# A change to a kernel

A Trainium2 kernel in Tile. Each change is traced through the code before it is run; then its result is given, and at the end why.

## The inputs

From the reference program:

~~~python
D_MODEL = 1024
BATCH = 1
SEQ = 1024
DEPTH = 2
CTX_LEN = 256
GRID_W = 64
D_MIX = D_MODEL
EPS = 1e-6
A_HEADS = 4
A_DK = 128
A_DV = 128
A_QK_WIDTH = A_HEADS * A_DK
A_WIDTH = A_HEADS * A_DV
A_CONV = 5
A_CHUNK = 64
B_HEADS = 4
B_NOPE = 64
B_ROPE = 32
B_V = 64
B_Q_LORA = 192
B_KV_LORA = 128
B_WIDTH = B_HEADS * B_V
B_QBLOCK = 128
ROPE_THETA = 10000.0
C_WIDTH = D_MIX - A_WIDTH - B_WIDTH
C_CONV = 3
IN_SIZES = (A_QK_WIDTH, A_QK_WIDTH, A_WIDTH, A_WIDTH, 2 * A_HEADS, 2 * A_HEADS,
            B_Q_LORA, B_KV_LORA + B_ROPE, B_WIDTH,
            C_WIDTH, C_WIDTH, C_WIDTH, C_WIDTH)
N_IN = sum(IN_SIZES)
kernel_name = "hybrid_parallel_heads_dit_block"
F32 = jnp.float32
_drawn_inputs = setup_inputs
def setup_inputs(seed: int = 0) -> dict:
    key = jax.random.key(seed)
    ks = jax.random.split(key, 20)
    nrm = lambda k, shape, s: jax.random.normal(k, shape, F32) * s
    x = nrm(ks[0], (BATCH, SEQ, D_MODEL), 1.0)
    c = nrm(ks[1], (BATCH, D_MODEL), 1.0)
    ctx = nrm(ks[2], (BATCH, CTX_LEN, D_MODEL), 1.0)
    c_ctx = nrm(ks[3], (D_MODEL,), 1.0)
    w_ada = nrm(ks[4], (DEPTH, D_MODEL, 3 * D_MODEL), 0.5 * D_MODEL ** -0.5)
    b_ada = nrm(ks[5], (DEPTH, 3 * D_MODEL), 0.02)
    norm_g = 1.0 + nrm(ks[6], (DEPTH, D_MODEL), 0.1)
    w_in = nrm(ks[7], (DEPTH, D_MODEL, N_IN), D_MODEL ** -0.5)
    gdn_conv = nrm(ks[8], (DEPTH, A_CONV, 2 * A_QK_WIDTH + A_WIDTH), A_CONV ** -0.5)
    gdn_a_log = jnp.log(jax.random.uniform(ks[9], (DEPTH, 2, A_HEADS), F32, 1.0, 16.0))
    dt = jnp.exp(jax.random.uniform(ks[10], (DEPTH, 2, A_HEADS), F32, math.log(1e-3), math.log(1e-1)))
    gdn_dt_bias = dt + jnp.log(-jnp.expm1(-dt))
    gdn_norm_g = 1.0 + nrm(ks[11], (DEPTH, A_DV), 0.1)
    mla_q_norm_g = 1.0 + nrm(ks[12], (DEPTH, B_Q_LORA), 0.1)
    mla_w_qb = nrm(ks[13], (DEPTH, B_Q_LORA, B_HEADS * (B_NOPE + B_ROPE)), B_Q_LORA ** -0.5)
    mla_kv_norm_g = 1.0 + nrm(ks[14], (DEPTH, B_KV_LORA), 0.1)
    mla_w_kvb = nrm(ks[15], (DEPTH, B_KV_LORA, B_HEADS * (B_NOPE + B_V)), B_KV_LORA ** -0.5)
    conv_w = nrm(ks[16], (DEPTH, C_CONV, C_WIDTH), C_CONV ** -0.5)
    w_out = nrm(ks[17], (DEPTH, D_MIX, D_MODEL), D_MIX ** -0.5)
    final_norm_g = 1.0 + nrm(ks[18], (D_MODEL,), 0.1)
    return {"x": x, "c": c, "ctx": ctx, "c_ctx": c_ctx, "w_ada": w_ada, "b_ada": b_ada,
            "norm_g": norm_g, "w_in": w_in, "gdn_conv": gdn_conv, "gdn_a_log": gdn_a_log,
            "gdn_dt_bias": gdn_dt_bias, "gdn_norm_g": gdn_norm_g, "mla_q_norm_g": mla_q_norm_g,
            "mla_w_qb": mla_w_qb, "mla_kv_norm_g": mla_kv_norm_g, "mla_w_kvb": mla_w_kvb,
            "conv_w": conv_w, "w_out": w_out, "final_norm_g": final_norm_g}
def setup_inputs(seed=0):
    import zlib
    import numpy as np
    out = dict(_drawn_inputs(seed))
    spreads = {}
    factors = {'ctx': 4.294,
     'c_ctx': 5.896,
     'gdn_norm_g': 2.864,
     'mla_q_norm_g': 8.0,
     'mla_w_qb': 4.418,
     'mla_kv_norm_g': 8.0}
    for name, (base, spread) in spreads.items():
        noise = np.random.default_rng([zlib.crc32(name.encode()), seed]).standard_normal(out[name].shape)
        drawn = base * np.exp(spread * noise) if base else spread * noise
        out[name] = __import__('jax').numpy.asarray(drawn.astype(out[name].dtype))
    for name, factor in factors.items():
        out[name] = (out[name] * factor).astype(out[name].dtype)
    return out
~~~

## The kernel

This version passes the check below. Parts that the changes do not touch are left out, as marked.

~~~python
from contextlib import ExitStack
import concourse.bass as bass
import concourse.tile as tile
from concourse import mybir
from concourse._compat import with_exitstack
F32 = mybir.dt.float32
F32R = mybir.dt.float32r
ACTF = mybir.ActivationFunctionType
ALU = mybir.AluOpType
AX = mybir.AxisListType
D = 1024
KD = 8
NT = 10
NX = 8
TOK = 1280
# ... lines 16 to 22 stand in the diff
@with_exitstack
def kernel_body(
    ctx: ExitStack,
    tc: tile.TileContext,
    x: bass.AP,
# ... lines 28 to 31 left out
    b_ada: bass.AP,
# ... lines 33 to 45 left out
    cst_in: bass.AP,
    out: bass.AP,
    dbg=None,
):
    nc = tc.nc
    DEPTH = w_ada.shape[0]
# ... lines 52 to 58 stand in the diff
        return sb.tile(shape, dtype, tag=name, name=name, bufs=1)
    def bank():
        return ps.tile([128, 512], F32, tag="b", name="bank", bufs=8)
    def dram(shape, name):
        return dr.tile(shape, F32, tag=name, name=name, bufs=1)
    def dump(name, ap):
        if dbg is not None and name in dbg:
            nc.sync.dma_start(out=dbg[name], in_=ap)
    V, A, P, T, S = nc.vector, nc.scalar, nc.gpsimd, nc.tensor, nc.sync
    def bc(ap, n):
        return ap.unsqueeze(2).to_broadcast([ap.shape[0], ap.shape[1], n])
    def split(raw, hi, lo):
        A.activation(out=hi, in_=raw, func=ACTF.Copy)
        V.tensor_tensor(out=lo, in0=raw, in1=hi.bitcast(F32), op=ALU.subtract)
    def copy_a(out, in_):
        A.activation(out=out, in_=in_, func=ACTF.Copy)
    def mm3(outp, pairs):
        n = len(pairs)
        for q, (lh, rh) in enumerate(pairs):
            T.matmul(outp, lhsT=lh, rhs=rh, start=q == 0, stop=q == n - 1)
    class Sched:
# ... lines 80 to 82 left out
        def add(self, *gens):
            for g in gens:
                self.lanes.append([self.now, g])
        def pool(self, gens, width):
            it = iter(gens)
            def worker():
                for g in it:
                    yield from g
            self.add(*[worker() for _ in range(width)])
        def tick(self, dt):
            self.now += dt
            for lane in list(self.lanes):
                if lane[0] <= self.now:
                    d = next(lane[1], self)
                    if d is self:
                        self.lanes.remove(lane)
                    else:
                        lane[0] = self.now + (3.0 if d is None else d)
        def until(self, cond):
            n = 0
            while not cond():
                self.tick(1.0)
                n += 1
                assert n < 3000
    sch = Sched()
    class Flags(dict):
        def put(self, key, delay=0.0):
# ... lines 110 to 126 stand in the diff
    cx_d = dram([2, 128, TOK], "cx_d")
    bx_d = dram([128, NT, 2, 128], "bx_d")
    mla_d = dram([NT, 128, 352], "mla_d")
    kt_d = dram([NT, 128, 4, 128], "kt_d")
# ... lines 131 to 136 left out
    xs_d = dram([NT, 128, D], "xs_d")
# ... lines 138 to 140 left out
    csl = const([128, KD, 32], "csl")
    gt = {nm: const([128, NT, 8], nm) for nm in ("beta", "gc", "negeg", "bco", "bd", "gtot")}
    beta, gc, negeg, bco, bd, gtot = (gt[k] for k in ("beta", "gc", "negeg", "bco", "bd", "gtot"))
    ab = const([128, NT, 16], "ab")
    ssk = const([128, 4, NT], "ssk")
    ssq = const([128, 4, NT], "ssq")
    rki = const([128, 4, NT], "rki")
    s_1 = const([128, 4, NT], "s_1")
# ... lines 149 to 158 stand in the diff
        S.dma_start(out=rows[68:74], in_=conv_w[l].rearrange("t (b p) -> (t b) p", p=128))
        S.dma_start(out=rows[74:75], in_=gdn_norm_g[l:l + 1])
# ... lines 161 to 172 stand in the diff
            self.pc = None
        def load(self, third, q, k4, wa):
            c0 = third * 1024 + 256 * q
            S.dma_start(out=wa, in_=w_ada[self.l, 512 * k4:512 * k4 + 512, c0:c0 + wa.shape[2]].rearrange("(k p) f -> p k f", p=128))
        def mm(self, k4, wa):
            if k4 == 0:
                self.pm = bank()
# ... lines 180 to 214 stand in the diff
                wa = st([128, 4, 256], "P4", name="wa")
# ... lines 216 to 227 stand in the diff
        return x[0, i * 128:(i + 1) * 128, :] if i < NX else ctx_in[0, (i - NX) * 128:(i - NX + 1) * 128, :]
    def alloc_h(g):
        n = GROUPS[g][1]
        if g < 2:
            return tuple(st([128, KD, n], "B16", F32R, name=f"h_{w}") for w in ("hi", "lo"))
        hc = st([128, 2, KD, n], "B16", F32R, name="h_c")
# ... lines 234 to 236 left out
    def load_x(l, i):
        xt = st([128, D], "T5", name="xt")
        S.dma_start(out=xt, in_=x_src(l, i))
        return xt
    def x_norm(xt, dst=None):
        s2 = st([128, 1], "st", name="s2")
        jk = st([128, D], "P4", name="jk")
        A.activation(out=jk, in_=xt, func=ACTF.Square, accum_out=s2)
        P.tensor_scalar(s2, s2, 1.0 / D, EPS, ALU.mult, ALU.add)
        P.tensor_tensor(s2, s2, nhalf[:, 0:1], ALU.pow)
        dst = jk if dst is None else dst
        V.tensor_scalar(dst, xt, s2, None, ALU.mult)
        return dst
    def h_tile(l, i, xn, h):
        y = LY[l]
        t = 1 if i >= NX else 0
        off = i * 128 - GROUPS[grp(i)][0]
        for q in range(2):
            pt = bank()
            for k in range(4):
                T.transpose(pt[:, k * 128:(k + 1) * 128], xn[:, (4 * q + k) * 128:(4 * q + k + 1) * 128], ident)
            hm = st([128, 4, 128], "P2", name="hm")
            for k in range(4):
                kk = 4 * q + k
                A.activation(out=hm[:, k], in_=pt[:, k * 128:(k + 1) * 128], func=ACTF.Identity,
                             scale=y["A2"][:, t, kk:kk + 1], bias=y["B2"][:, t, kk:kk + 1])
# ... lines 263 to 265 left out
            yield 1.0
    pc = bank()
    T.transpose(pc[:, 0:16], crow, ident[0:16, 0:16])
    A.activation(out=csl[:, :, 0:2].rearrange("p k t -> p t k"),
# ... lines 270 to 290 stand in the diff
        S.dma_start(out=wr, in_=w_in[l, :, c0:c0 + 128].rearrange("(k p) f -> p k f", p=128))
        return wr
    def split_w(wr):
        w = st([128, 2, KD, 128], "W8", F32R, name="w")
        split(wr, w[:, 0], w[:, 1])
        return w
    for l in range(DEPTH):
        last = l == DEPTH - 1
        n_act = NX if last else NT
        col = LY[l]["col"]
        S.dma_start(out=dtb[:, 0], in_=gdn_dt_bias[l].rearrange("a b -> (a b)").partition_broadcast(128))
        S.dma_start(out=dtb[:, 1], in_=gdn_a_log[l].rearrange("a b -> (a b)").partition_broadcast(128))
        wm, wmf = [], Flags()
        def load_mla():
            wm.extend(st([128, KD, N_AB], "B16", F32R, name=f"wm_{w}") for w in ("hi", "lo"))
            def get(k2):
                wr = st([128, 2, N_AB], "P4", name="wr")
                S.dma_start(out=wr, in_=w_in[l, 256 * k2:256 * k2 + 256, O_AB:O_AB + N_AB].rearrange("(k p) f -> p k f", p=128))
                return wr
            raws = [get(0), get(1)]
            for k2 in range(4):
                yield 2.0
                kk = slice(2 * k2, 2 * k2 + 2)
                split(raws.pop(0), wm[0][:, kk], wm[1][:, kk])
                if k2 < 2:
                    raws.append(get(k2 + 2))
            wmf.put(0)
# ... lines 318 to 328 left out
        def mla_tile(i):
            off = i * 128 - GROUPS[grp(i)][0]
            h_hi, h_lo = hg[grp(i)]
            pm = bank()
# ... lines 333 to 335 left out
            ml = st([128, 352], "P2", name="ml")
# ... lines 337 to 354 left out
        def gates_():
            A.activation(out=beta, in_=ab[:, :, 0:8], func=ACTF.Exp, scale=-1.0)
            V.tensor_scalar(beta, beta, 1.0, None, ALU.add)
            V.reciprocal(out=beta, in_=beta)
            av = st([128, NT, 8], "sm", name="av")
            e = st([128, NT, 8], "sm", name="e")
            V.tensor_tensor(out=av, in0=ab[:, :, 8:16], in1=dtb[:, 0:1].to_broadcast([128, NT, 8]), op=ALU.add)
            V.tensor_scalar(e, av, -1.0, None, ALU.mult)
            V.tensor_tensor(out=e, in0=e, in1=av, op=ALU.min)
            A.activation(out=e, in_=e, func=ACTF.Exp)
            eal = st([128, 8], "st", name="eal")
            A.activation(out=eal, in_=dtb[:, 1], func=ACTF.Exp)
            zz = st([128, NT, 8], "sm", name="zz")
            V.tensor_scalar(zz, e, 2.0, None, ALU.add)
            V.reciprocal(out=zz, in_=zz)
            V.tensor_tensor(out=zz, in0=zz, in1=e, op=ALU.mult)
            z2 = st([128, NT, 8], "sm", name="z2")
            V.tensor_tensor(out=z2, in0=zz, in1=zz, op=ALU.mult)
            V.tensor_scalar(e, z2, 2.0 / 17, 2.0 / 15, ALU.mult, ALU.add)
            for q in (13, 11, 9, 7, 5, 3, 1):
                V.tensor_tensor(out=e, in0=e, in1=z2, op=ALU.mult)
                V.tensor_scalar(e, e, 2.0 / q, None, ALU.add)
            V.tensor_tensor(out=e, in0=e, in1=zz, op=ALU.mult)
            V.scalar_tensor_tensor(out=e, in0=av, scalar=0.0, in1=e, op0=ALU.max, op1=ALU.add)
            V.scalar_tensor_tensor(out=e, in0=e, scalar=-1.0, in1=eal.unsqueeze(1).to_broadcast([128, NT, 8]),
                                   op0=ALU.mult, op1=ALU.mult)
            yield 12.0
            pg = bank()
            pg3 = pg[:, 0:160].rearrange("p (w i f) -> p w i f", w=2, i=NT)
            T.matmul(pg3[:, 0, :, 0:4], lhsT=cst[:, C_UP:C_UP + 128], rhs=e[:, :, 0:4], start=True, stop=True)
            T.matmul(pg3[:, 0, :, 4:8], lhsT=cst[:, C_LO:C_LO + 128], rhs=e[:, :, 4:8], start=True, stop=True)
            T.matmul(pg3[:, 1], lhsT=cst[:, C_ONE:C_ONE + 128], rhs=e, start=True, stop=True)
            V.tensor_copy(out=gc, in_=pg3[:, 0])
            A.activation(out=gtot, in_=pg3[:, 1], func=ACTF.Exp)
            V.tensor_tensor(out=bd, in0=pg3[:, 1], in1=gc, op=ALU.subtract)
            A.activation(out=bd, in_=bd, func=ACTF.Exp)
            eg = st([128, NT, 8], "sm", name="eg")
            A.activation(out=eg, in_=gc, func=ACTF.Exp)
            V.tensor_scalar(negeg, eg, -1.0, None, ALU.mult)
            yield
            to_rows(gc.rearrange("p a b -> p (a b)"), 0)
            to_rows(eg.rearrange("p a b -> p (a b)"), 1)
        def segs(n_tok):
            return [s for s in SEGS if s[0] < n_tok]
        def parts(n_tok):
            return [(g, t0, n, 2 + t0 if g < 2 else 1030) for g, (t0, n) in enumerate(GROUPS) if t0 < n_tok]
        class Block:
# ... lines 402 to 408 left out
            def mm(self, g):
                t0, n = GROUPS[g]
                pb = bank()
                for q, (wi, hi) in enumerate(((0, 0), (0, 1), (1, 0))):
                    for k in range(KD):
                        T.matmul(pb[:, 0:n], lhsT=self.w[:, wi, k, :], rhs=hg[g][hi][:, k, :], start=q + k == 0, stop=q == 2 and k == KD - 1)
                    sch.tick(0.0034 * n)
                self.ps[g] = pb
# ... lines 417 to 433 left out
        def conv_block(nm, h):
            n_tok = 1024 if (last and nm == "q") else TOK
# ... lines 436 to 459 left out
            def post1(b):
                sg = None
                if nm != "q":
                    sg = st([128, NT, 128], "T5", name="sg")
                ss = ssk if nm == "k" else ssq
                jk = st([128, 128], "h5", name="jk2") if nm != "v" else None
                for g, t0, n, _ in parts(n_tok):
                    pt = bank()
                    i0, m = t0 // 128, n // 128
                    for i in range(m):
                        T.transpose(pt[:, i * 128:(i + 1) * 128], src(i0 + i), ident)
                    p3 = pt[:, 0:n].rearrange("p (i d) -> p i d", i=m)
                    if nm == "v":
                        V.tensor_tensor(out=sg[:, i0:i0 + m], in0=p3, in1=bc(rki[:, h, i0:i0 + m], 128), op=ALU.mult)
                        continue
                    for i in range(m):
                        A.activation(out=jk, in_=pt[:, i * 128:(i + 1) * 128], func=ACTF.Square, accum_out=ss[:, h, i0 + i:i0 + i + 1])
                    if nm == "k":
                        V.tensor_copy(out=sg[:, i0:i0 + m], in_=p3)
                if nm == "k":
                    S.dma_start(out=kt_d[:, :, h, :].rearrange("i p d -> p i d"), in_=sg)
                    P.tensor_scalar(rki[:, h, :], ss[:, h, :], 1.0, EPS, ALU.mult, ALU.add)
                    P.tensor_tensor(rki[:, h, :], rki[:, h, :], half[:, 0:NT], ALU.pow)
                if nm == "v":
                    S.dma_start(out=vr_d[:, :, h, :].rearrange("i p d -> p i d"), in_=sg)
                if nm == "k" and h == 3:
                    r2 = st([128, 4, NT], "h5", name="r2")
                    V.tensor_scalar(r2, ssk, EPS, None, ALU.add)
                    V.reciprocal(out=r2, in_=r2)
                    for d in range(2):
                        V.tensor_tensor(out=bco[:, :, 4 * d:4 * d + 4], in0=beta[:, :, 4 * d:4 * d + 4],
                                        in1=r2.rearrange("p h i -> p i h"), op=ALU.mult)
                    V.tensor_tensor(out=bd, in0=bd, in1=bco, op=ALU.mult)
                    def bco_rows():
                        bt = st([128, 2, NT, 4], "h5", name="bt")
# ... lines 495 to 506 stand in the diff
        def z_block(base, j, dst):
            hold = {}
            def post_g(b, g):
                t0, n = GROUPS[g]
                if "z" not in hold:
                    hold["z"] = st([128, TOK], "T5", name="zs")
                A.activation(out=hold["z"][:, t0:t0 + n], in_=b.ps[g][:, 0:n], func=ACTF.Silu)
                if t0 + n == n_tok_a:
                    S.dma_start(out=dst[j, :, 0:n_tok_a], in_=hold["z"][:, 0:n_tok_a])
            def post0(b):
                for g, _, _, _ in parts(n_tok_a):
# ... lines 518 to 522 left out
        def c_block(j, part):
            hi = 1026 if last else 1286
            def post0(b):
                pr = parts(n_tok_a)
# ... lines 527 to 549 left out
        prepped, based, merged = Flags(), Flags(), Flags()
        def prep(i):
# ... lines 552 to 569 left out
            for bk in range(4):
                r = slice(32 * bk, 32 * bk + 32)
                P.tensor_copy(out=dg[r], in_=M[r, :, r])
            S.dma_start(out=mb_d[i].rearrange("h p c -> p h c"), in_=dg)
            prepped.put(i, 5.0)
        def prep_q(i):
            E = st([128, 4, 128], "P2", name="Eq")
            S.dma_start(out=E, in_=e_d[i])
            yield
            gcb = st([128, 8, 128], "P4", name="gcb")
            P.affine_select(out=gcb[:, 0:4], in_=E, pattern=[[0, 4], [1, 128]], base=0, channel_multiplier=-1,
                            compare_op=ALU.is_ge, fill=0.0)
            P.affine_select(out=gcb[:, 4:8], in_=E, pattern=[[0, 4], [-1, 128]], base=0, channel_multiplier=1,
                            compare_op=ALU.is_ge, fill=0.0)
            yield
            pq = bank()
            q3 = pq.rearrange("p (h f) -> p h f", h=4)
            for h in range(4):
                T.matmul(q3[:, h, :], lhsT=kq("k", h, i), rhs=kq("q", h, i), start=True, stop=True)
            for d in range(2):
# ... lines 590 to 596 stand in the diff
            bb = st([128, 32], "st", name="bb")
            for d in range(2):
                p0 = slice(64 * d, 64 * d + 64)
                S.dma_start(out=Mb[p0].rearrange("p a b -> p (a b)"),
                            in_=mb_d[i0:i0 + 4].rearrange("i h (b r) c -> (i h b) (r c)", b=4))
                S.dma_start(out=bb[p0], in_=row_d[2, 40 * d + 4 * i0:40 * d + 4 * i0 + 16, :].rearrange("q (b c) -> (q b) c", b=4))
            yield 4.0
            L = st([128, 32, 32], "T5", name="L")
            V.tensor_tensor(out=L[0:64], in0=Mb[0:64], in1=bc(bb[0:64], 32), op=ALU.mult)
            V.tensor_tensor(out=L[64:128], in0=Mb[64:128].rearrange("p a b -> p b a"),
                            in1=bb[64:128].unsqueeze(1).to_broadcast([64, 32, 32]), op=ALU.mult)
            N = Mb
            V.memset(N, 0.0)
            V.memset(N.rearrange("p a b -> p (a b)")[:, 0:1024:33], 1.0)
            yield
            for k in range(31, 0, -1):
                w = 32 - k
                pr = st([128, 256], "sm", name="pr")
# ... lines 615 to 622 stand in the diff
            based.put(bt, 4.0)
        def merge(i, bt, tl):
            while not based.ok(bt):
                yield 1.0
            M = st([128, 4, 128], "P2", name="Mm")
            S.dma_start(out=M, in_=mm_d[i])
            tt = st([128, 1152], "T5", name="tt")
# ... lines 630 to 632 left out
            N = st([128, 2, 4, 128], "P4", name="N")
            P.memset(N, 0.0)
# ... lines 635 to 637 left out
            for bk in range(4):
                r = slice(32 * bk, 32 * bk + 32)
                P.tensor_copy(out=N[r, :, :, r], in_=nd[r])
            V.transpose(tt[:, 256:512], tt[:, 0:256])
            P.memset(nt6, 0.0)
# ... lines 643 to 675 left out
            for h in range(4):
                for d in range(2):
                    a, e = 64 * d, 64 * (1 - d)
                    T.matmul(z23[e:e + 64, h, :], lhsT=M[a:a + 64, h, e:e + 64], rhs=nt6[a:a + 64, h, :],
                             start=True, stop=True, tile_position=(a, e))
            A.activation(out=Z2, in_=z23, func=ACTF.Copy, scale=-1.0)
            yield
            n23 = bank()[:, 0:256].rearrange("p (h c) -> p h c", h=4)
            for h in range(4):
                for d in range(2):
                    a, e = 64 * d, 64 * (1 - d)
                    T.matmul(n23[a:a + 64, h, :], lhsT=Z2[e:e + 64, h, :], rhs=N[e:e + 64, d, h, e:e + 64],
                             start=True, stop=True, tile_position=(e, a))
            for d in range(2):
                a, e = 64 * d, 64 * (1 - d)
                copy_a(N[a:a + 64, d, :, e:e + 64], n23[a:a + 64])
            S.dma_start(out=nn_d[i], in_=N)
            merged.put(i, 3.0)
        batches = ((6, 7, 8, 9), (0, 1, 2, 3), (4, 5))
        merges = [merge(i, bt, i - (6, 0, 2)[bt]) for bt in range(3) for i in batches[bt]]
        def run_blocks(blocks, hooks):
            n = len(blocks)
            for q in range(n):
# ... lines 699 to 706 stand in the diff
                    blocks[q + 3].load()
# ... lines 708 to 717 stand in the diff
            wq_r = st([128, 2, 384], "P4", name="wq_r")
            S.dma_start(out=wq_r[:, 0], in_=mla_w_qb[l, 0:128, :])
            S.dma_start(out=wq_r[0:64, 1], in_=mla_w_qb[l, 128:192, :])
            wk_r = st([128, 512], "P2", name="wk_r")
            for w in range(2):
                S.dma_start(out=wk_r[:, 256 * w:256 * w + 256].rearrange("p (h f) -> p h f", h=4),
                            in_=mla_w_kvb[l].rearrange("p (h s f) -> s p h f", h=4, s=2)[w])
            wq = st([128, 2, 2, 384], "W8", F32R, name="wq")
            for b_, m in ((0, 128), (1, 64)):
                V.tensor_scalar(wq_r[0:m, b_], wq_r[0:m, b_], col[0:m, 75 + b_:76 + b_], sc, ALU.mult, ALU.mult)
                split(wq_r[0:m, b_], wq[0:m, 0, b_], wq[0:m, 1, b_])
            wk = st([128, 2, 512], "P4", F32R, name="wk")
            V.tensor_scalar(wk_r, wk_r, col[:, 77:78], None, ALU.mult)
            split(wk_r, wk[:, 0], wk[:, 1])
            qkv.update(wq=wq, wk=wk)
            sch.add(q_tile(act[0]))
        kvf = Flags()
        def kv_lane(i):
            while len(merged) < NT:
# ... lines 737 to 747 left out
            cs = slice(i * 128, (i + 1) * 128)
# ... lines 749 to 751 left out
            kvf.put(i)
        act = [i for i in (8, 9, 0, 1, 2, 3, 4, 5, 6, 7) if i < n_act]
        Q = {}
        def q_tile(i):
            mq = st([128, 192], "P2", name="mq")
            S.dma_start(out=mq, in_=mla_d[i, :, 0:192])
            yield 3.0
            pt = bank()
            T.transpose(pt[:, 0:128], mq[:, 0:128], ident)
            T.transpose(pt[0:64, 128:256], mq[:, 128:192], ident)
            qa = st([128, 2, 2, 128], "P2", F32R, name="qa")
            for b_, m in ((0, 128), (1, 64)):
                src = pt[0:m, b_ * 128:b_ * 128 + 128]
                copy_a(qa[0:m, 0, b_], src)
                V.tensor_tensor(out=qa[0:m, 1, b_], in0=src, in1=qa[0:m, 0, b_].bitcast(F32), op=ALU.subtract)
            yield 2.0
            pq = bank()
            mm3(pq[:, 0:384], [(qa[0:m, a_, b_], qkv["wq"][0:m, w_, b_]) for b_, m in ((0, 128), (1, 64)) for a_, w_ in ((0, 0), (1, 0), (0, 1))])
            qs = st([128, 4, 96], "P2", name="qs")
# ... lines 771 to 777 stand in the diff
            qt = st([128, 2, 4, 128], "P4", F32R, name="qt")
            p3 = pt[0:96].rearrange("p (h f) -> p h f", h=4)
            copy_a(qt[0:96, 0], p3)
            V.tensor_tensor(out=qt[0:96, 1], in0=p3, in1=qt[0:96, 0].bitcast(F32), op=ALU.subtract)
            Q[i] = dict(qt=qt, sums=st([128, 4, 3], "st", name="sums"), P={}, PT={}, o={})
# ... lines 783 to 787 left out
        todo = [8, 9] * last + [i for i in range(NT) if i < NX or not last]
        def mla_next():
            i = todo.pop(0)
            mla_tile(i)
            sch.tick(3.7)
        def fill(cond):
            while not cond():
                if todo and wmf.ok(0) and hdone.ok(todo[0]):
                    mla_next()
# ... lines 797 to 802 stand in the diff
                yield 5.0
                x_norm(xt, xt)
                yield 2.0
                if grp(i) not in hg:
# ... lines 807 to 824 stand in the diff
                    pass
                hdone.put(i)
                if i == 0:
                    for _ in ml:
                        pass
                    for b in z2:
                        b.load()
# ... lines 832 to 837 stand in the diff
            for b, b.w in zip(z2, zpre):
                pass
            sch.add(load_mla())
        S.dma_start(out=dtb[:, 0], in_=gdn_dt_bias[l].rearrange("a b -> (a b)").partition_broadcast(128))
        S.dma_start(out=dtb[:, 1], in_=gdn_a_log[l].rearrange("a b -> (a b)").partition_broadcast(128))
        for b in z2:
            b.mm(0)
        fill(lambda: hdone.ok(4, 5, 6, 7))
# ... lines 846 to 849 left out
        if not last:
            for b in z2:
                b.mm(1)
                b.post_g(b, 1)
            fill(lambda: hdone.ok(8, 9))
        for q, b in enumerate(z2):
            g = parts(n_tok_a)[-1][0]
            b.mm(g)
            bl[q].split()
            b.post_g(b, g)
        bl[2].load()
# ... lines 861 to 867 stand in the diff
                    yield from prep_q(i)
                free.put("q")
            sch.add(lane())
        def start_prep():
            sch.pool([prep(i) for bt in batches for i in bt], 1)
        def start_base():
            def bases():
                for bt in range(3):
                    yield from base_inverse(bt, batches[bt])
            sch.add(bases())
        def start_merge():
            todo_m = list(merges)
            def worker(first):
                while todo_m:
                    if first or (len(based) == 3 and free.ok("ada", "q")):
                        yield from todo_m.pop(0)
# ... lines 884 to 897 stand in the diff
        kh = st([128, 4, 1024], "B16", F32R, name="kh")
        kl = st([128, 4, 1024], "B16", F32R, name="kl")
        kc = st([128, 2, 4, 256], "W8", F32R, name="kc")
        vx = st([128, NT, 256], "B16", name="vx")
        def v_tile(i):
            cs = slice(i * 128, (i + 1) * 128)
            pv = bank()
            wv = wk[:, :, 256:512]
            mm3(pv[:, 0:256], ((ckv[0][:, cs], wv[:, 0]), (ckv[1][:, cs], wv[:, 0]), (ckv[0][:, cs], wv[:, 1])))
            copy_a(vx[:, i], pv[:, 0:256])
        def k_pair(h0):
            ws = wk[:, :, 64 * h0:64 * h0 + 128]
            for g in (2, 0, 1):
                t0, n = GROUPS[g]
                cs = slice(t0, t0 + n)
                pk = bank()
                mm3(pk[:, 0:n], ((ws[:, 0], ckv[0][:, cs]), (ws[:, 0], ckv[1][:, cs]), (ws[:, 1], ckv[0][:, cs])))
# ... lines 915 to 956 left out
        def a_pv(i, pair):
# ... lines 958 to 968 left out
            if pair == 1:
                sm = st([128, 4], "st", name="smr")
# ... lines 971 to 997 left out
        def recur(d):
# ... lines 999 to 1013 left out
            for s, i in enumerate(order[d]):
                if nxt is None:
                    while not merged.ok(i):
# ... lines 1017 to 1024 left out
                if s:
                    p3 = bank().rearrange("p (h f) -> p h f", h=4)
                    for h in range(4):
                        T.matmul(p3[:, h], lhsT=kq("k", h, i), rhs=Sd[:, h], start=True, stop=True)
                    for h in range(4):
                        V.scalar_tensor_tensor(out=X[:, h], in0=p3[:, h], scalar=negeg[:, i, g0 + h:g0 + h + 1], in1=X[:, h],
                                               op0=ALU.mult, op1=ALU.add)
# ... lines 1032 to 1038 stand in the diff
                vd = st([128, 4, 128], "P2", name="vd")
                V.tensor_tensor(out=vd, in0=v3, in1=bc(bd[:, i, g0:g0 + 4], 128), op=ALU.mult)
                if need_o:
# ... lines 1042 to 1048 stand in the diff
                if need_o:
                    o3 = bank().rearrange("p (h f) -> p h f", h=4)
                    for h in range(4):
                        if s:
                            T.matmul(o3[:, h], lhsT=qd[:, h], rhs=Sd[:, h], start=True, stop=False)
                        T.matmul(o3[:, h], lhsT=ld["qk"][:, h], rhs=vv[:, h], start=not s, stop=True)
                if s:
                    for h in range(4):
                        V.scalar_tensor_tensor(out=Sd[:, h], in0=Sd[:, h], scalar=gtot[:, i, g0 + h:g0 + h + 1], in1=d3[:, h],
                                               op0=ALU.mult, op1=ALU.add)
                else:
                    V.tensor_copy(out=Sd, in_=d3)
                if need_o:
                    ot = st([128, 4, 128], "P2", name="ot")
                    if i in seen:
                        S.dma_start(out=ot, in_=o_d[i])
                        V.tensor_tensor(out=ot, in0=o3, in1=ot, op=ALU.add)
                    else:
                        copy_a(ot, o3)
# ... lines 1068 to 1084 left out
        gates = []
# ... lines 1086 to 1105 left out
        def finish(i):
# ... lines 1107 to 1120 left out
            P.tensor_tensor(so, so, nhalf[:, 0:4], ALU.pow)
            V.tensor_tensor(out=so, in0=so, in1=s_1[:, :, i], op=ALU.mult)
            V.tensor_tensor(out=ot, in0=ot, in1=bc(so, 128), op=ALU.mult)
            yield 3.0
            pt = bank()
            for h in range(4):
                T.transpose(pt[:, h * 128:(h + 1) * 128], ot[:, h], ident)
            V.scalar_tensor_tensor(out=raw[:, 0:4, :], in0=pt.rearrange("p (h f) -> p h f", h=4), scalar=col[:, 74:75], in1=za,
                                   op0=ALU.mult, op1=ALU.mult)
            mix = st([128, 2, KD, 128], "W8", F32R, name="mix")
            split(raw, mix[:, 0], mix[:, 1])
            xt = load_x(l, i)
            done[i] = xt
            yield 3.5
            for q in range(2):
                pw = bank()
                wh, wl = wo[q]
                mm3(pw, [(mix[:, a_, k], w_[:, k]) for a_, w_ in ((0, wh), (1, wh), (0, wl)) for k in range(KD)])
                cs = slice(512 * q, 512 * q + 512)
# ... lines 1140 to 1155 stand in the diff
        def ahead(q):
            for lag in (2, 1, 0):
                if 0 <= q - lag < n_act:
                    next(fg[q - lag], None)
        def h_lane(i, nl):
            xn = x_norm(done[i], done[i] if i in act[6:9] else None)
            yield 2.0
            while grp(i) == 1 and not wof.ok(1):
# ... lines 1164 to 1166 left out
            yield from h_tile(nl, i, xn, hg[grp(i)])
            hdone.put(i, 1.0)
        sch.add(load_wo())
# ... lines 1170 to 1249 left out
~~~

## The check

Each version is built for the chip and then run in the instruction-level simulator with its race detector on. The run must end, and the outputs must be finite and agree with the reference within bounds. A version can fail by a data race, a semaphore race, a deadlock, NaN or inf, wrong values, a read of memory that it has not written, or a refusal by the build. The simulator fills memory that was never written with NaN and refuses most reads of bytes that still belong to an earlier tile. Tile gives a tile its slot at its first write; tiles of one tag take their slots in the order in which the code first writes them, while other ready work may be reordered; a deadlock over slots is found when the kernel is built.

## Change 1, to the kernel above

~~~diff
--- before.py
+++ after.py
@@ -16,7 +16,7 @@
 EPS = 1e-6
 O_Q, O_K, O_V, O_ZA, O_AB, O_ZB, O_H, O_BG, O_CG, O_ZC = 0, 512, 1024, 1536, 2048, 2416, 2672, 2928, 3184, 3440
 N_AB = 368
-C_ID, C_UP, C_LO, C_ONE, C_COS, C_SIN, C_SEL, C_SUM, C_END = 0, 128, 256, 384, 512, 640, 768, 1024, 1056
+C_ID, C_SUM, C_UP, C_LO, C_ONE, C_COS, C_SIN, C_SEL, C_END = 0, 128, 160, 288, 416, 544, 672, 800, 1056
 GROUPS = ((0, 512), (512, 512), (1024, 256))
 SEGS = ((0, 2, 1024), (1024, 1030, 256))
 PADW = 1288
@@ -52,7 +52,7 @@
     sb = ctx.enter_context(tc.tile_pool(name="sb", bufs=1))
     ps = ctx.enter_context(tc.tile_pool(name="ps", bufs=1, space=bass.MemoryType.PSUM))
     dr = ctx.enter_context(tc.tile_pool(name="dr", bufs=1, space=bass.MemoryType.DRAM))
-    BUFS = {"B16": 7, "B4": 2, "W8": 2, "T5": 5, "P4": 4, "P2": 7, "sm": 4, "h5": 2, "st": 8}
+    BUFS = {"B16": 7, "B4": 2, "W8": 2, "T5": 5, "P4": 4, "P2": 7, "sm": 4, "h5": 2, "br": 1, "st": 8}
     def st(shape, tag, dtype=F32, name=None):
         return sb.tile(shape, dtype, tag=tag, name=name or tag, bufs=BUFS[tag])
     def const(shape, name, dtype=F32):
@@ -110,17 +110,17 @@
             self[key] = sch.now + delay
         def ok(self, *keys):
             return all(k in self and self[k] <= sch.now for k in keys)
-    crow = const([16, 128], "crow")
+    crow = st([16, 128], "sm", name="crow")
     S.dma_start(out=crow[0:8], in_=c[0].rearrange("(k p) -> k p", p=128))
     S.dma_start(out=crow[8:16], in_=c_ctx.rearrange("(k p) -> k p", p=128))
     cst = const([128, C_END], "cst")
-    S.dma_start(out=cst, in_=cst_in)
+    S.dma_start(out=cst[:, 0:C_UP], in_=cst_in[:, 0:C_UP])
     ident = cst[:, C_ID:C_ID + 128]
     cos = cst[:, C_COS:C_COS + 128].rearrange("p (t f) -> p t f", t=8)
     sin = cst[:, C_SIN:C_SIN + 128].rearrange("p (t f) -> p t f", t=8)
-    half = const([128, 40], "half")
+    half = const([128, NT], "half")
     P.memset(half, 0.5)
-    nhalf = const([128, 40], "nhalf")
+    nhalf = const([128, 4], "nhalf")
     P.memset(nhalf, -0.5)
     za_d = dram([4, 128, TOK], "za_d")
     zb_d = dram([2, 128, TOK], "zb_d")
@@ -149,10 +149,10 @@
     s_2 = const([128, 4, NT], "s_2")
     dtb = const([128, 2, 8], "dtb")
     P.memset(csl, 0.0)
-    LY = [dict(A2=const([128, 2, KD], f"A2{l}"), B2=const([128, 2, KD], f"B2{l}"), col=const([128, 78], f"col{l}"),
+    LY = [dict(A2=const([128, 2, KD], f"A2{l}"), B2=const([128, 2, KD], f"B2{l}"), col=const([128, 102], f"col{l}"),
                gate=dram([2, D], f"gate_d{l}")) for l in range(DEPTH)]
     def vectors(l):
-        rows = st([78, 128], "sm", name="rows")
+        rows = st([102, 128], "sm", name="rows")
         P.memset(rows, 0.0)
         S.dma_start(out=rows[0:60], in_=gdn_conv[l].rearrange("t (b p) -> (t b) p", p=128))
         S.dma_start(out=rows[60:68], in_=norm_g[l].rearrange("(k p) -> k p", p=128))
@@ -161,12 +161,12 @@
         S.dma_start(out=rows[75:76], in_=mla_q_norm_g[l:l + 1, 0:128])
         S.dma_start(out=rows[76:77, 0:64], in_=mla_q_norm_g[l:l + 1, 128:192])
         S.dma_start(out=rows[77:78], in_=mla_kv_norm_g[l:l + 1])
+        S.dma_start(out=rows[78:102], in_=b_ada[l].rearrange("(k p) -> k p", p=128))
         yield 4.0
         pc = bank()
-        T.transpose(pc[:, 0:78], rows, ident[0:78, 0:78])
-        copy_a(LY[l]["col"], pc[:, 0:78])
+        T.transpose(pc[:, 0:102], rows, ident[0:102, 0:102])
+        copy_a(LY[l]["col"], pc[:, 0:102])
     csum = cst[:, C_SUM:C_SUM + 32]
-    one_row = cst[0:1, C_ONE:C_ONE + 32]
     class Ada:
         def __init__(self, l, thirds):
             self.l, self.thirds, self.y = l, thirds, LY[l]
@@ -180,35 +180,31 @@
             for r in range(4):
                 T.matmul(self.pm[32 * r:32 * r + 32, 0:256], lhsT=csl[:, 4 * k4 + r, :], rhs=wa[:, r, :],
                          start=k4 == 0, stop=k4 == 1, tile_position=(0, 32 * r))
+        def bias(self, q):
+            c0 = 2048 + 256 * q
+            brow = st([2, 256], "br", name="brow")
+            S.dma_start(out=brow, in_=b_ada[self.l, c0:c0 + 256].partition_broadcast(2))
+            return brow
         def close(self, third, q, brow=None):
-            c0 = third * 1024 + 256 * q
-            if brow is None:
-                brow = st([1, 256], "sm", name="brow")
-                S.dma_start(out=brow, in_=b_ada[self.l:self.l + 1, c0:c0 + 256])
             ms = st([128, 256], "sm", name="ms")
             copy_a(ms, self.pm[:, 0:256])
-            yield 4.0
+            yield 3.0
+            pc = bank()
             if third == 2:
-                pg = bank()
-                T.matmul(pg[0:32, 0:256], lhsT=one_row, rhs=brow, start=True, stop=False)
-                T.matmul(pg[0:32, 0:256], lhsT=csum, rhs=ms, start=False, stop=True)
-                gr = st([2, 256], "sm", name="gr")
-                copy_a(gr, pg[0:2, 0:256])
-                S.dma_start(out=self.y["gate"][:, 256 * q:256 * q + 256], in_=gr)
+                T.matmul(pc[0:32, 0:256], lhsT=csum, rhs=ms, start=True, stop=True)
+                V.tensor_tensor(out=brow, in0=pc[0:2, 0:256], in1=brow, op=ALU.add)
+                S.dma_start(out=self.y["gate"][:, 256 * q:256 * q + 256], in_=brow)
                 return
-            pc = bank()
             p3 = pc[:, 0:4].rearrange("p (b t) -> p b t", b=2)
             for b in range(2):
-                bs = slice(128 * b, 128 * b + 128)
-                T.matmul(p3[:, b], lhsT=brow[:, bs], rhs=one_row[:, 0:2], start=True, stop=False)
-                T.matmul(p3[:, b], lhsT=ms[:, bs], rhs=csum[:, 0:2], start=False, stop=True)
-            ks = slice(2 * q, 2 * q + 2)
-            if third == 0:
-                V.tensor_copy(out=self.y["B2"][:, :, ks], in_=p3.rearrange("p b t -> p t b"))
-            else:
-                for t in range(2):
-                    V.scalar_tensor_tensor(out=self.y["A2"][:, t, ks], in0=p3[:, :, t], scalar=1.0,
-                                           in1=self.y["col"][:, 60 + 2 * q:62 + 2 * q], op0=ALU.add, op1=ALU.mult)
+                T.matmul(p3[:, b], lhsT=ms[:, 128 * b:128 * b + 128], rhs=csum[:, 0:2], start=True, stop=True)
+            out = self.y["A2" if third else "B2"][:, :, 2 * q:2 * q + 2]
+            cols = self.y["col"]
+            def row(c0):
+                return cols[:, c0 + 2 * q:c0 + 2 * q + 2].unsqueeze(1).to_broadcast([128, 2, 2])
+            V.tensor_tensor(out=out, in0=p3.rearrange("p b t -> p t b"), in1=row(78 + 8 * third), op=ALU.add)
+            if third:
+                V.scalar_tensor_tensor(out=out, in0=out, scalar=1.0, in1=row(60), op0=ALU.add, op1=ALU.mult)
         def lane(self):
             todo = [(t, q, k4) for t in self.thirds for q in range(4) for k4 in range(2)]
             def get(n):
@@ -216,12 +212,14 @@
                 self.load(*todo[n], wa)
                 return wa
             for n, (t, q, k4) in enumerate(todo):
+                if k4 == 0:
+                    brow = self.bias(q) if t == 2 else None
                 wa = get(n)
-                yield 6.0
+                yield 6.5
                 self.mm(k4, wa)
                 if k4 == 1:
-                    yield 1.0
-                    yield from self.close(t, q)
+                    yield 1.5
+                    yield from self.close(t, q, brow)
     def x_src(l, i):
         if l:
             return xs_d[i]
@@ -270,21 +268,16 @@
                  in_=pc[:, 0:16].rearrange("p (t k) -> p t k", t=2), func=ACTF.Silu)
     ad = Ada(0, (0, 1))
     aws = [st([128, 4, 1024], "B16", name="wa0") for _ in range(4)]
-    x4 = []
     def aw(n):
         t, k4, hf = n // 4, (n // 2) % 2, n % 2
         ad.load(t, 2 * hf, k4, aws[2 * t + k4][:, :, 512 * hf:512 * hf + 512])
-    brows = st([1, 2048], "W8", name="brows")
-    S.dma_start(out=brows, in_=b_ada[0:1, 0:2048])
-    for n in range(5):
+    for n in range(4):
         aw(n)
     vec0 = vectors(0)
     next(vec0)
-    aw(5)
-    x4 += [load_x(0, 0), load_x(0, 1)]
-    aw(6)
-    x4 += [load_x(0, 2), load_x(0, 3)]
-    aw(7)
+    for n in range(4, 8):
+        aw(n)
+    S.dma_start(out=cst[:, C_UP:C_END], in_=cst_in[:, C_UP:C_END])
     hg, hdone = {}, Flags()
     def load_w(l, c0):
         wr = st([128, KD, 128], "P4", name="wr")
@@ -495,12 +488,12 @@
                         P.tensor_copy(out=bt, in_=bco.rearrange("p i (d h) -> p d i h", d=2))
                         yield 12.0
                         to_rows(bt.rearrange("p d i h -> p (d i h)"), 2)
+                        prepped.put("rows", 4.0)
                     sch.add(bco_rows())
                 if nm == "q" and h == 3:
                     m = n_tok // 128
                     V.tensor_scalar(s_2[:, :, 0:m], ssq[:, :, 0:m], 128.0, 128.0 * EPS, ALU.mult, ALU.add)
-                    nh = nhalf.rearrange("p (h i) -> p h i", h=4)
-                    P.tensor_tensor(s_1[:, :, 0:m], s_2[:, :, 0:m], nh[:, :, 0:m], ALU.pow)
+                    P.tensor_tensor(s_1[:, :, 0:m], s_2[:, :, 0:m], nhalf.unsqueeze(2).to_broadcast([128, 4, m]), ALU.pow)
                     V.reciprocal(out=s_2[:, :, 0:m], in_=s_2[:, :, 0:m])
             return Block(base * 128, n_tok, post0, post1)
         n_tok_a = n_act * 128
@@ -590,7 +583,7 @@
                 V.tensor_tensor(out=gcb[:, 4 * d:4 * d + 4], in0=q3, in1=gcb[:, 4 * d:4 * d + 4], op=ALU.mult)
             S.dma_start(out=qk_d[i].rearrange("p d h f -> p (d h) f"), in_=gcb)
         def base_inverse(bt, tiles):
-            while not prepped.ok(*tiles):
+            while not prepped.ok("rows", *tiles):
                 yield 1.0
             i0 = min(tiles[0], NT - 4) if len(tiles) == 4 else 2
             Mb = st([128, 32, 32], "T5", name="Mb")
@@ -615,8 +608,8 @@
                 pv = pr[:, 0:k * w].rearrange("p (a b) -> p a b", a=k)
                 V.tensor_tensor(out=pv, in0=bc(L[:, 0:k, k], w), in1=N[:, k:k + 1, k:32].to_broadcast([128, k, w]), op=ALU.mult)
                 V.tensor_tensor(out=N[:, 0:k, k:32], in0=N[:, 0:k, k:32], in1=pv, op=ALU.subtract)
-                if k % 5 == 1:
-                    yield 4.0
+                if k % 3 == 1:
+                    yield 2.8
             V.tensor_copy(out=L[0:64], in_=N[0:64])
             V.tensor_copy(out=L[64:128], in_=N[64:128].rearrange("p a b -> p b a"))
             S.dma_start(out=blk_o[bt].rearrange("d i h (b r) c -> (d i h b) (r c)", b=4), in_=L.rearrange("p a b -> p (a b)"))
@@ -699,8 +692,10 @@
                 if q in hooks:
                     hooks[q]()
                 b = blocks[q]
-                for g, _, w, _ in parts(b.n_tok):
+                for n_g, (g, _, w, _) in enumerate(parts(b.n_tok)):
                     b.mm(g)
+                    if n_g == 0 and q > 1 and blocks[q - 2].post1:
+                        blocks[q - 2].post1(blocks[q - 2])
                 if q + 2 < n:
                     blocks[q + 2].split()
                 if q + 3 < n:
@@ -708,10 +703,6 @@
                 if q == n - 2:
                     load_qkv()
                 b.post0(b)
-                if q and blocks[q - 1].post1:
-                    blocks[q - 1].post1(blocks[q - 1])
-            if blocks[-1].post1:
-                blocks[-1].post1(blocks[-1])
         qkv = {}
         sc = 96.0 ** -0.5
         def load_qkv():
@@ -771,7 +762,7 @@
             copy_a(qs.rearrange("p h f -> p (h f)"), pq[:, 0:384])
             if i < NX:
                 rope(qs[:, :, 64:96], i, 4)
-            yield 4.0
+            yield 6.0
             pt = bank()
             for h in range(4):
                 T.transpose(pt[0:96, h * 128:(h + 1) * 128], qs[:, h, :], ident)
@@ -797,6 +788,12 @@
                 else:
                     sch.tick(1.0)
                     assert sch.now < 1e4, (l, todo, hdone, wmf)
+        free = Flags()
+        def adas():
+            yield from Ada(l, (2,)).lane()
+            if not last:
+                yield from Ada(l + 1, (0, 1)).lane()
+            free.put("ada")
         if l == 0:
             def x_lane(i):
                 xt = load_x(0, i)
@@ -807,18 +804,19 @@
                     hg[grp(i)] = alloc_h(grp(i))
                 yield from h_tile(0, i, xt, hg[grp(i)])
                 hdone.put(i, 1.0)
+            x4 = [load_x(0, 0), load_x(0, 1)]
+            ml = load_mla()
+            next(ml)
+            x4 += [load_x(0, 2), load_x(0, 3)]
             for n, (t, q) in enumerate((t, q) for t in (0, 1) for q in range(4)):
-                if n == 4:
+                if n == 1:
                     next(vec0, None)
-                if n in (4, 6):
-                    for xt in x4[n - 4:n - 2]:
-                        x_norm(xt, xt)
                 for k4 in range(2):
                     ad.mm(k4, aws[2 * t + k4][:, :, 256 * q:256 * q + 256])
-                for _ in ad.close(t, q, brows[:, 1024 * t + 256 * q:1024 * t + 256 * q + 256]):
+                for _ in ad.close(t, q):
                     pass
-            ml = load_mla()
-            next(ml)
+            for xt in x4:
+                x_norm(xt, xt)
             hg[0] = alloc_h(0)
             for i in range(4):
                 for _ in h_tile(0, i, x4[i], hg[0]):
@@ -832,6 +830,7 @@
                         b.split()
                 if i == 2:
                     sch.pool([x_lane(j) for j in range(4, NT)], 2)
+                    sch.add(adas())
                 if i:
                     mla_next()
         else:
@@ -861,7 +860,6 @@
         if not last:
             sch.add(vectors(l + 1))
         fill(lambda: not todo)
-        free = Flags()
         def start_prep_q():
             def lane():
                 for i in range(n_act):
@@ -884,14 +882,11 @@
                     else:
                         yield 1.0
             sch.add(worker(True), worker(False))
-        def adas():
-            yield from Ada(l, (2,)).lane()
-            if not last:
-                yield from Ada(l + 1, (0, 1)).lane()
-            free.put("ada")
         def start_kv():
             sch.pool([kv_lane(i) for i in range(NT)], 3)
-        sch.add(gates_(), adas())
+        sch.add(gates_())
+        if last:
+            sch.add(adas())
         run_blocks(bl, {4: start_prep, 5: start_base, 9: start_prep_q, 8: start_merge, 21: start_kv})
         sch.until(lambda: len(kvf) == NT)
         wk, ckv, pes = qkv["wk"], qkv["c"], qkv["pe"]
@@ -1032,7 +1027,7 @@
                     if need_o:
                         qsrc = KQ["q"][0][:, :, i * 128:(i + 1) * 128] if i < NX else KQ["q"][1][:, :, (i - NX) * 128:(i - NX + 1) * 128]
                         P.tensor_tensor(qd, qd, qsrc, ALU.mult)
-                    yield 2.0
+                    yield 2.8
                 v3 = bank().rearrange("p (h f) -> p h f", h=4)
                 for h in range(4):
                     T.matmul(v3[:, h], lhsT=ld["n"][:, h], rhs=X[:, h], start=True, stop=True)
@@ -1042,7 +1037,7 @@
                     vv = ld["vr"]
                     for h in range(4):
                         A.activation(out=vv[:, h], in_=v3[:, h], func=ACTF.Copy, scale=bco[:, i, g0 + h:g0 + h + 1])
-                yield 1.8
+                yield 2.6
                 d3 = bank().rearrange("p (h f) -> p h f", h=4)
                 for h in range(4):
                     T.matmul(d3[:, h], lhsT=ld["kt"][:, h], rhs=vd[:, h], start=True, stop=True)
@@ -1140,16 +1135,19 @@
                 tm = st([128, 512], "P2", name="tm")
                 V.tensor_tensor(out=tm, in0=pw, in1=gates[0 if i < NX else 1][:, cs], op=ALU.mult)
                 V.tensor_tensor(out=xt[:, cs], in0=xt[:, cs], in1=tm, op=ALU.add)
+                if last:
+                    if q == 0:
+                        sf = st([128, 2], "st", name="sf")
+                    A.activation(out=tm, in_=xt[:, cs], func=ACTF.Square, scale=D ** -0.5, accum_out=sf[:, q:q + 1])
             if not last:
                 S.dma_start(out=xs_d[i], in_=xt)
-            else:
-                sf = st([128, 1], "st", name="sf")
-                tm = st([128, D], "P4", name="tm")
-                A.activation(out=tm, in_=xt, func=ACTF.Square, accum_out=sf)
-                P.tensor_scalar(sf, sf, 1.0 / D, EPS, ALU.mult, ALU.add)
-                P.tensor_tensor(sf, sf, nhalf[:, 0:1], ALU.pow)
-                V.scalar_tensor_tensor(out=xt, in0=xt, scalar=sf, in1=gates[1], op0=ALU.mult, op1=ALU.mult)
-                S.dma_start(out=out[0, i * 128:(i + 1) * 128, :], in_=xt)
+                return
+            V.scalar_tensor_tensor(out=sf[:, 0:1], in0=sf[:, 0:1], scalar=EPS, in1=sf[:, 1:2], op0=ALU.add, op1=ALU.add)
+            P.tensor_tensor(sf[:, 0:1], sf[:, 0:1], nhalf[:, 0:1], ALU.pow)
+            for q in range(2):
+                cs = slice(512 * q, 512 * q + 512)
+                V.scalar_tensor_tensor(out=xt[:, cs], in0=xt[:, cs], scalar=sf[:, 0:1], in1=gates[1][:, cs], op0=ALU.mult, op1=ALU.mult)
+                S.dma_start(out=out[0, i * 128:(i + 1) * 128, cs], in_=xt[:, cs])
         done, hdone, zpre = {}, Flags(), []
         fg = [finish(i) for i in act]
         hg.clear()
~~~

### Trace

1. The diff, hunk by hunk.
- `C_*` offsets reordered, `C_SUM` now at 128; width `C_END` still 1056.
- `BUFS` gains `"br": 1`.
- `crow` moves from its own const tile to tag "sm".
- `cst` is loaded in two DMAs, columns 0:160 and later 160:1056.
- `half` shrinks to [128,10] and `nhalf` to [128,4].
- `col` grows from 78 to 102 columns; `rows` is [102,128] and takes 24 rows of `b_ada`.
- `Ada` gains `bias`; `close` drops the ones-row matmul and adds the bias on VectorE, from `col` or `brow`.
- `lane` gets `brow` and new delays.
- The layer-0 prologue drops `brows`, moves `x4`, and resumes `vec0` at `n == 1` instead of `n == 4`.
- `prepped` gains key "rows", awaited by `base_inverse`.
- `s_1` takes a broadcast `nhalf`.
- `run_blocks` calls `post1` two blocks late.
- `adas` and `free` move earlier.
- Delays change in `base_inverse`, `q_tile` and `recur`.
- The last layer's final norm is split into halves through `sf` [128,2].

2. Offsets: ID 0..128, SUM 128..160, UP ..288, LO ..416, ONE ..544, COS ..672, SIN ..800, SEL 800..1056. Every width equals its old one: SEL was 768..1024, which is 256, and SUM was 32. The host packing of `cst_in` is left out. The first DMA covers `ident` and `csum`, which are all that the prologue transposes and `close` need. The second, `cst[:, C_UP:C_END]`, is issued before `gates_` and `rope` are traced. These readers are ordered after their writer.

3. `rows`: `b_ada[l]` has 3072 values, or 24 rows of 128, and rows 78..102 hold them. `P.memset(rows, 0.0)` covers the remainder, including the right half of row 76. The transpose has input [102,128], identity [102,102] and output [128,102]. `copy_a(LY[l]["col"], pc[:, 0:102])` writes exactly the 102 columns. These shapes agree.

4. `close`, values. Bias chunk index is 8*third + 2q + b. `row(78 + 8 * third)` gives columns 78+8*third+2q and the next, so third 0 reads 78..85 and third 1 reads 86..93. The broadcast is [128, t=2, b=2], and `p3.rearrange("p b t -> p t b")` has the same order. The two matmuls `p3[:, b]` are each start and stop: the second clears written-bits over the bank but no data, as the Trainium skill's PSUM page states, so b=0 survives. VectorE gets one PSUM input. A2 becomes (value+bias+1)*g with `row(60)`. The arithmetic is right, given a written `col`.

5. Does `col` hold data when `close` first reads it? In the old version third 0 did not read `col`, which was first used at third 1, that is n = 4. Now `close` reads `col` for both thirds. The writer for layer 0 is the generator `vec0 = vectors(0)`. The prologue's `next(vec0)` runs it as far as `yield 4.0`: memset and DMAs into `rows`, with no transpose and no `copy_a`. `vec0` is not added to `sch`, so only an explicit `next` resumes it.

6. The loop by hand.
- n=0, (t,q)=(0,0): `if n == 1` is false. `ad.mm(0, ...)` and `ad.mm(1, ...)` fill `pm`. `for _ in ad.close(t, q): pass` then drives `close` to its end: `copy_a(ms, ...)`, a yield that the loop swallows, two matmuls, then `V.tensor_tensor(out=out, in0=..., in1=row(78 + 8 * third), ...)`. With third=0 and q=0 that reads `LY[0]["col"][:, 78:80]`.
- n=1: `next(vec0, None)` now emits the transpose and `copy_a` into `col`. Its `close` reads columns 80..81, after the write.
- n=4: third 1, columns 86..87 and 60..61, written.
- n=7: third 1, q=3, columns 92..93 and 66..67, written.
So the read at n=0 precedes the first write of `col` in program order.

7. Could another line have written `col0` earlier? Its creation is `col=const([128, 102], f"col{l}")`, with no memset. The other printed uses, `col[0:m, 75 + b_:...]`, `col[:, 77:78]` and `col[:, 74:75]`, are reads. Could dependency tracking turn the order round? It records accesses as they are traced, so the later `copy_a` waits for the earlier read (write after read). Delays such as `yield 4.0` have no effect in this direct loop. The tile has no written bytes, and by the slot rule no slot, at that read. The suspicion stands on every schedule.

8. Downstream: if the read were let through, `B2[:, :, 0:2]` would hold NaN, and `h_tile` uses it as activation bias for k = 0 and 1 of every tile of layer 0. That is a consequence of the unwritten read, not an earlier fault.

9. Layer 1: `Ada(1, (0, 1))` reads `LY[1]["col"]`, written by `vectors(1)`, which is added after the layer-0 fills. `adas` now starts at `i == 2`, but first runs Ada(0,(2,)): 4 q × (6.5+6.5+1.5+3), about 70 time units. Whether `vectors(1)` has run by then depends on ticks in left-out lines; it remains a second, less certain risk of the same kind.

10. `brow` with one "br" slot: in one lane, `bias` at k4=0 precedes `close` at k4=1, and the next `bias` follows the gate DMA's issue. The next first write waits for that release, with no cycle. The in-place add takes PSUM [2,256] and SBUF [2,256], both starting at partition 0.

11. `crow` in "sm" is read by one transpose before the slots come round; its DMAs fill all 16 rows. `half[:, 0:NT]` fits 10, `nhalf[:, 0:4]` fits 4, and the broadcast [128,4,m] matches `s_1`.

12. `run_blocks`: `post1` of block q-2 is called for q=2..n-1, so blocks n-2 and n-1 get none. The block list is left out; z blocks at the end would have none to call. "rows" is put by `bco_rows` after `to_rows`, and `base_inverse` waits for it.

13. `sf`: two sums of (x·D^-0.5)² are combined as (sf0+EPS)+sf1, then raised to -0.5. Both columns are written in the q loop before the read.

14. Weighing: the read of `col` at n=0 is certain and comes in the prologue, before the doubtful places of steps 9 and 12. The forecast is a failure by a read of never-written memory, with NaN only as its after-effect.

Verdict before the run: it reads memory that it has not written, or goes out of bounds (chance of passing: 4 in 100).

### Result

The version read memory that it had not written, or went out of bounds.

~~~text
RuntimeError: Attempt to read data for sbuf tensor col0_105 (id: 26) accessed memory that's uninitialized
~~~

## Trying a fix

Steps 5 and 6 found it: `col0_105` is `LY[0]["col"]`, read uninitialized by the first `close` at n=0. A repair can resume `vec0` before that `close`; testing `n == 0` does so and keeps the bias in `col`. Step 9's layer-1 case likely holds by timing.

~~~diff
--- before.py
+++ after.py
@@ -810,5 +810,5 @@
             x4 += [load_x(0, 2), load_x(0, 3)]
             for n, (t, q) in enumerate((t, q) for t in (0, 1) for q in range(4)):
-                if n == 1:
+                if n == 0:
                     next(vec0, None)
                 for k4 in range(2):
~~~

The transpose and `copy_a` into `col` are now traced before the first `close`, so all eight calls read written columns. No tile, slot or bank is added, and the last use of `rows` is traced before the first `ms`. What remains is layer 1: its first `close` that reads `col` comes about 87 time units after `adas` starts, and `vectors(1)` likely finishes sooner, though left-out lines decide it. The late `post1` calls of step 12 are a lesser risk. Chance of passing: 85 in 100.

The patched version passed the check.

The run confirms that with `next(vec0, None)` at n = 0 the message is gone and no second fault shows; the patched version was not run on a chip. The patch cures the fault and keeps the rest of the change. By the code alone, a `next` between the `ad.mm` loop and `close` at n = 0 would also serve; that was not run. The layer-1 remark was a guess at left-out lines.

## Why change 1 failed

The rule is the message's: no read by a VectorE instruction, as here, of memory that nothing has written. Dependencies follow the traced order, so a copy traced later waits on the read and cannot supply it.

In the kernel before the change, third 0 added `brows` by matmul and used no `col`. The first use was at n = 4, behind `if n == 4`.

By the code alone, a chip would compute `B2[:, :, 0:2]` for layer 0 from whatever bytes stood in `col`.

The trace in hindsight. The forecast was right; step 6 decided it, with steps 5 and 7 naming the writer and ruling out a reordering. One detail of step 9 is false: `sch.add(vectors(l + 1))` does not come after all the layer-0 fills, since it stands before the last of them, `fill(lambda: not todo)`. The forecast does not rest on it. Step 9, on whether `vectors(1)` runs before `Ada(1, (0, 1))` reads `col`, and step 12, on the last two blocks getting no `post1`, rested on left-out lines; the patched version leaves both alone and passed, so neither fails the check. Step 2 left the host packing of `cst_in` open, and the same pass speaks for it. The NaN of step 8 was not run, since the checker stopped at the read.

To carry over. When a change makes a step read a tile filled by a hand-advanced generator, count the `next` calls up to the first read, at the first loop trip too, and check that the writing part lies before it.
